# A change to a kernel

A Trainium2 kernel in Tile. Each change is traced through the code before it is run; then its result is given, and at the end why.

## The inputs

From the reference program:

~~~python
D_MODEL = 1024
BATCH = 1
SEQ = 256
DEPTH = 2
N_MIXERS = 2
N_HEADS = 8
HEAD_DIM = D_MODEL // N_HEADS
ATTN_WIDTH = N_HEADS * HEAD_DIM
BLOCK = 256
TOPK_BLOCKS = 3
QUERY_CHUNK = 32
CONV_WIDTH = 3
D_FF = int(math.ceil((8 * D_MODEL / 3) / 256) * 256)
N_ATTN_LAYERS = (DEPTH + 1) // 2
N_CONV_LAYERS = DEPTH // 2
EPS = 1e-6
kernel_name = "hybrid_moba_shortconv_adaln"
_drawn_inputs = setup_inputs
def setup_inputs(seed: int = 0) -> dict:
    key = jax.random.key(seed)
    ks = jax.random.split(key, 16)
    f32 = jnp.float32
    nrm = lambda k, shape, s: (jax.random.normal(k, shape, f32) * s)
    return {
        "x": nrm(ks[0], (BATCH, SEQ, D_MODEL), 1.0),
        "c": nrm(ks[1], (BATCH, D_MODEL), 1.0),
        "w_ada": nrm(ks[2], (DEPTH, D_MODEL, 6 * D_MODEL), 0.5 * D_MODEL ** -0.5),
        "b_ada": nrm(ks[3], (DEPTH, 6 * D_MODEL), 0.02),
        "norm_mix": 1.0 + nrm(ks[4], (DEPTH, D_MODEL), 0.02),
        "norm_ffn": 1.0 + nrm(ks[5], (DEPTH, D_MODEL), 0.02),
        "w_qkv": nrm(ks[6], (N_ATTN_LAYERS, D_MODEL, 3 * ATTN_WIDTH), D_MODEL ** -0.5),
        "w_o": nrm(ks[7], (N_ATTN_LAYERS, ATTN_WIDTH, D_MODEL), ATTN_WIDTH ** -0.5),
        "q_gain": 1.0 + nrm(ks[8], (N_ATTN_LAYERS, HEAD_DIM), 0.02),
        "k_gain": 1.0 + nrm(ks[9], (N_ATTN_LAYERS, HEAD_DIM), 0.02),
        "w_in": nrm(ks[10], (N_CONV_LAYERS, D_MODEL, 3 * D_MODEL), D_MODEL ** -0.5),
        "conv_w": nrm(ks[11], (N_CONV_LAYERS, CONV_WIDTH, D_MODEL), CONV_WIDTH ** -0.5),
        "w_out": nrm(ks[12], (N_CONV_LAYERS, D_MODEL, D_MODEL), D_MODEL ** -0.5),
        "w_gate_up": nrm(ks[13], (DEPTH, D_MODEL, 2 * D_FF), D_MODEL ** -0.5),
        "w_down": nrm(ks[14], (DEPTH, D_FF, D_MODEL), D_FF ** -0.5),
    }
def setup_inputs(seed=0):
    import zlib
    import numpy as np
    out = dict(_drawn_inputs(seed))
    spreads = {}
    factors = {'norm_mix': 4.619, 'norm_ffn': 6.491, 'q_gain': 8.0, 'k_gain': 8.0}
    for name, (base, spread) in spreads.items():
        noise = np.random.default_rng([zlib.crc32(name.encode()), seed]).standard_normal(out[name].shape)
        drawn = base * np.exp(spread * noise) if base else spread * noise
        out[name] = __import__('jax').numpy.asarray(drawn.astype(out[name].dtype))
    for name, factor in factors.items():
        out[name] = (out[name] * factor).astype(out[name].dtype)
    return out
~~~

## The kernel

This version passes the check below.

~~~python
from contextlib import ExitStack, nullcontext
import concourse.bass as bass
import concourse.tile as tile
from concourse import mybir
from concourse._compat import with_exitstack
from concourse.masks import make_identity
F32 = mybir.dt.float32
F32R = mybir.dt.float32r
BF16 = mybir.dt.bfloat16
AF = mybir.ActivationFunctionType
ALU = mybir.AluOpType
AX = mybir.AxisListType
P = 128
S = 256
D = 1024
KD = D // P
H = 8
HD = 128
DEPTH = 2
D_FF = 2816
KF = D_FF // P
CW = 256
EPS = 1e-6
MASKED = -1e30
SH_M, SC_M, G_M, SH_F, SC_F, G_F = range(6)
N_COLS = DEPTH * 48 + 58 + KD
@with_exitstack
def trunk_kernel(ctx: ExitStack, tc: tile.TileContext, out_in, x_t, cols_in, scale_in, shift_in, ada_in, qk_rows, kv_in,
                 o_in, in_in, gu_in, down_in, out_f):
    nc = tc.nc
    const = ctx.enter_context(tc.tile_pool(name="const", bufs=1))
    wpool = ctx.enter_context(tc.tile_pool(name="wpool", bufs=1))
    act = ctx.enter_context(tc.tile_pool(name="act", bufs=1))
    tmp = ctx.enter_context(tc.tile_pool(name="tmp", bufs=2))
    psum = ctx.enter_context(tc.tile_pool(name="psum", bufs=1, space=bass.MemoryType.PSUM))
    def ps_gemm(name):
        return psum.tile([P, 2, CW], F32, tag="gemm", name=name, bufs=4)
    def ps_misc(name):
        return psum.tile([P, 512], F32, tag="misc", name=name, bufs=2)
    def ps_alt2(name):
        return psum.tile([P, 2, CW], F32, tag="alt", name=name, bufs=2)
    def ps_alt(name):
        return psum.tile([P, 512], F32, tag="alt", name=name, bufs=2)
    cols = const.tile([P, N_COLS], F32, name="cols")
    nc.sync.dma_start(cols, cols_in)
    b_cols, v_cols, c_cols = cols[:, :DEPTH * 48], cols[:, DEPTH * 48:N_COLS - KD], cols[:, N_COLS - KD:]
    ident = const.tile([P, P], F32, name="ident")
    make_identity(nc, ident)
    one = const.tile([P, 1], F32, name="one")
    nc.vector.memset(one, 1.0)
    firsts = const.tile([P, 1], F32, name="firsts")
    nc.vector.memset(firsts, 0.0)
    for g in range(4):
        nc.vector.memset(firsts[32 * g:32 * g + 1], 1.0)
    inv_d = const.tile([P, 1], F32, name="inv_d")
    nc.vector.memset(inv_d, 1.0 / D)
    eps = const.tile([P, 1], F32, name="eps")
    nc.vector.memset(eps, EPS)
    causal = const.tile([P, P], F32, name="causal")
    nc.gpsimd.memset(causal, 0.0)
    nc.gpsimd.affine_select(out=causal, in_=causal, pattern=[[-1, P]], compare_op=ALU.is_ge, fill=MASKED, base=0,
                            channel_multiplier=1)
    mask_r = const.tile([P, P], F32R, name="mask_r")
    ident_r = const.tile([P, P], F32R, name="ident_r")
    sc = const.tile([P, KD], F32, name="sc")
    def load(src, n, name):
        wf = wpool.tile([P, 8, CW], F32, tag="wf", name=name, bufs=5)
        flat = wf.rearrange("p k c -> p (k c)")[:, :n]
        nc.sync.dma_start(flat, src)
        return flat
    lows, later = [], []
    def behind_of(ins):
        return tc.issue_after(ins) if ins is not None else nullcontext()
    def prep(src, nk, name, early=False, whole=False, hold=None):
        wf = load(src, nk * CW, "wf_" + name).rearrange("p (k c) -> p k c", c=CW)
        wh = wpool.tile([P, 8, CW], F32R, tag="wh", name="wh_" + name, bufs=3)
        wl = wpool.tile([P, 8, CW], F32R, tag="wl", name="wl_" + name, bufs=3)
        half = nk // 2
        for a, b in ((0, nk),) if whole else ((0, half), (half, nk)):
            def part(a=a, b=b):
                with tc.high_priority(400 if early and a == 0 else 0):
                    nc.scalar.activation(wh[:, a:b], wf[:, a:b], AF.Copy)
                    lows[:] = [nc.vector.tensor_sub(wl[:, a:b], wf[:, a:b], wh[:, a:b].bitcast(F32)).ins]
            if hold is None or a == 0:
                part()
            else:
                hold.append(part)
        return wh, wl
    mod = const.tile([P, DEPTH * 48], F32, name="mod")
    c_all = const.tile([P, D], F32, name="c_all")
    def ada_sum(dst, w, name):
        t = tmp.tile([P, D], F32, tag="prod", name="prod_" + name, bufs=1)
        nc.vector.scalar_tensor_tensor(t, w, 1.0, c_all, op0=ALU.mult, op1=ALU.mult, accum_out=dst)
    homes, behind, scaled = {}, [], []
    def landing(tag, n):
        t = both(tag, f"land_{tag}{n}")
        return [t[:, i, :2 * D] for i in range(2)]
    def at_home(pieces, tag):
        rooms = []
        for n, (_, *key) in enumerate(pieces):
            homes[tuple(key)] = (rooms, n, tag)
    def ada_piece(l, part, i):
        name = f"wa_{l}_{part}_{i}"
        if (l, part, i) in homes:
            rooms, n, tag = homes[l, part, i]
            if not rooms:
                rooms.extend(landing(tag, f"{l}{part}"))
            w = rooms[n % 2]
            nc.sync.dma_start(w, ada_in[l, part, i])
        else:
            w = load(ada_in[l, part, i], 2 * D, name)
        w = w.rearrange("p (n d) -> p n d", d=D)
        if (l, part, i) in homes:
            behind.append((l, part, i, w))
        else:
            last_shift = (l, part, i) == (0, SH_F, 3)
            with behind_of(lows[0] if (l, part) == (0, SH_F) else None), tc.high_priority(400 if last_shift else 0):
                ada_sums(l, part, i, w)
            ada_all_rows()
    SHARED = ((0, G_F), (1, SH_M), (1, SC_M), (1, G_M), (1, SC_F), (1, SH_F))
    def ada_sums(l, part, i, w):
        if (l, part) in SHARED:
            nc.vector.tensor_tensor(w, w, c_all.unsqueeze(1).to_broadcast([P, 2, D]), op=ALU.mult)
            scaled.append((l, part, i, w))
            return
        for n in range(2):
            ada_sum(mcol(l, part, 2 * i + n), w[:, n], f"{l}_{part}_{i}_{n}")
        ada_ends(l, part, i)
    def ada_rows(l, part, i, w):
        for n in range(2):
            nc.scalar.activation(w[:, n], w[:, n], AF.Copy, accum_out=mcol(l, part, 2 * i + n))
        ada_ends(l, part, i)
    def ada_all_rows():
        for args in scaled:
            ada_rows(*args)
        scaled.clear()
    def ada_ends(l, part, i):
        if i == 3:
            m = mod[:, l * 48 + part * KD:][:, :KD]
            nc.vector.tensor_add(m, m, b_cols[:, l * 48 + part * KD:][:, :KD])
            if part in (SC_M, SC_F):
                g = v_cols[:, (0 if part == SC_M else 16) + l * KD:][:, :KD]
                nc.vector.scalar_tensor_tensor(m, m, 1.0, g, op0=ALU.add, op1=ALU.mult)
    def mcol(l, part, k):
        i = l * 48 + part * KD + k
        return mod[:, i:i + 1]
    def ada_first(m):
        return tuple(wpool.tile([P, 8, CW], F32, tag="wf", name=f"wa0_{t}{m}", bufs=5)
                     .rearrange("p k c -> p (k c)").rearrange("p (n d) -> p n d", n=2) for t in ("sh", "sc"))
    def load_first(tiles, src, k):
        nc.sync.dma_start(tiles[:, k % 2], src[k])
    def first_rows(k, between=()):
        wf = wpool.tile([P, 8, CW], F32, tag="wf", name=f"wf_qk_{k}", bufs=5)
        flat = wf.rearrange("p k c -> p (k c)")
        n = D if k else D // 2
        nc.sync.dma_start(flat[:, :n], qk_rows[k][:, :n])
        for args in between:
            load_first(*args)
        nc.sync.dma_start(flat[:, n:D + D // 2], qk_rows[k][:, n:])
        return wf
    RAW = KD * (S + 2)
    def both(tag, name, dtype=F32):
        return act.tile([P, 2, {"a": KF * S + 16, "z": RAW, "h": KD * S}[tag]], dtype, tag=tag, name=name)
    def rows_of(t, nk):
        return t[:, :, :nk * S].rearrange("p c (k s) -> p c k s", s=S)
    def parts_of(t):
        return t[:, 0], t[:, 1]
    both("a", "first_a")
    xT = act.tile([P, KD, S], F32, name="xT")
    hs = parts_of(rows_of(both("h", "m0", F32R), KD))
    first_z = both("z", "first_z")
    x_tok = first_z[:, 0, :2 * D].rearrange("p (t d) -> p t d", d=D)
    for t in range(2):
        nc.sync.dma_start(x_tok[:, t], x_t[:, t])
    shifts, scales = ada_first(0)
    load_first(scales, scale_in, 0)
    load_first(shifts, shift_in, 0)
    wf = first_rows(0)
    qg = const.tile([P, 1], F32, name="qg")
    kg = v_cols[:, 57:58]
    def conv_col(j, k):
        return v_cols[:, 32 + j * KD + k:][:, :1]
    chunks = []
    def add(key, src, nk=KD):
        chunks.append(("w", key, src, nk))
    def ada(l, part):
        return [("a", l, part, i) for i in range(4)]
    def mix(adas, ws, skip=0):
        done = 0
        for i, w in enumerate(ws):
            chunks.append(w)
            want = (len(adas) * max(i + 1 - skip, 0)) // (len(ws) - skip)
            chunks.extend(adas[done:want])
            done = want
    def w(key, src, nk=KD):
        return ("w", key, src, nk)
    qkv = []
    for n, t in ((1, "k"), (2, "v")):
        for j in range(2 if t == "k" else 0, 4):
            qkv.append(w((t, j), kv_in[n * 4 + j - 6]))
    qkv += [w(("o", j), o_in[j]) for j in range(4)]
    adas = ada(0, G_M) + ada(0, SC_F) + ada(0, SH_F)
    for i, ch in enumerate(qkv):
        chunks.append(ch)
        chunks.extend(a for a, at in zip(adas, (2, 2, 2, 2, 4, 4, 4, 4, 7, 7, 8, 9)) if at == i)
    def ffn_chunks(l):
        gu, dn = [], []
        for j in range(KF // 2):
            gu.append(w(("g", l, j), gu_in[l, j]))
            gu.append(w(("u", l, j), gu_in[l, KF // 2 + j]))
        for j in range(4):
            for i, (a, n) in enumerate(((0, 8), (8, 8), (16, 6))):
                dn.append(w(("d", l, j, i), down_in[l, j][:, a * CW:(a + n) * CW], n))
        return gu, dn
    gu, dn = ffn_chunks(0)
    adas = ada(0, G_F) + ada(1, SH_M) + ada(1, SC_M)
    mix(adas, gu, 4)
    at_home(adas, "z")
    adas = ada(1, G_M) + ada(1, SC_F)
    mix(adas, dn)
    at_home(adas[2:], "h")
    cin = []
    for j in range(4):
        for n, t in ((1, "cg"), (2, "cu"), (0, "cb")):
            cin.append(w((t, j), in_in[n * 4 + j]))
    late = dict(zip((6, 8, 10, 12), ada(1, SH_F)))
    for i, ch in enumerate(cin + [w(("co", j), out_in[j]) for j in range(4)]):
        chunks.append(ch)
        if i in late:
            chunks.append(late[i])
    at_home(ada(1, SH_F), "a")
    gu, dn = ffn_chunks(1)
    mix(ada(1, G_F), gu, 4)
    at_home(ada(1, G_F), "z")
    mix([], dn)
    ready = {}
    pos = [0]
    order = [i for i, ch in enumerate(chunks) if ch[0] == "w"]
    place = {chunks[i][1]: n for n, i in enumerate(order)}
    AHEAD = 2
    first_two = [(t, l, 0) for t in "gu" for l in range(2)] + [("cg", 0), ("cu", 0)]
    def produce(upto, hold=None, put_off=False):
        while pos[0] < len(chunks) and pos[0] <= upto:
            ch = chunks[pos[0]]
            if ch[0] == "a":
                ada_piece(*ch[1:])
            else:
                due, behind[:] = list(behind), []
                ready[ch[1]] = prep(ch[2], ch[3], "_".join(map(str, ch[1])), ch[1] in first_two,
                                    in_one(*ch[1]), hold)
                def sums(due=due):
                    for args in due:
                        with behind_of(lows[0] if args[:3] == (0, G_F, 0) else None):
                            ada_sums(*args)
                    ada_all_rows()
                if hold is None and not put_off:
                    sums()
                else:
                    later.append(sums)
            pos[0] += 1
    def in_one(t, *at):
        return {"o": True, "g": 3 <= at[-1] < 10, "u": 3 <= at[-1] < 10, "d": len(at) > 1 and at[1] < 3,
                "cg": at[-1] >= 2, "cu": at[-1] >= 2, "cb": at[-1] >= 1}.get(t, False)
    def get(key, ahead=AHEAD):
        n = place[key]
        produce(order[min(n + ahead, len(order) - 1)])
        return ready.pop(key)
    def halves(t):
        return t.rearrange("p (a b) -> p a b" if len(t.shape) == 2 else "p o (a b) -> p o a b", a=2)
    def in_order(ps):
        return ps.rearrange("p (b a) -> p a b" if len(ps.shape) == 2 else "p o (b a) -> p o a b", a=2)
    def mm3(ps, lhs, rhs, first, last):
        (ah, al), (bh, bl) = lhs, (t.rearrange("p (a b) -> p b a", a=2) for t in rhs)
        ps = ps.rearrange("p (b a) -> p b a", a=2)
        nc.tensor.matmul(ps, ah, bh, start=first, stop=False, skip_group_check=True)
        nc.tensor.matmul(ps, ah, bl, start=False, stop=False, skip_group_check=True)
        nc.tensor.matmul(ps, al, bh, start=False, stop=last, skip_group_check=True)
    def feat_gemm(parts, xs, nk):
        xh, xl = xs
        for k in range(nk):
            for ps, (wh, wl) in parts:
                for o in range(2):
                    cs = slice(o * P, (o + 1) * P)
                    mm3(ps[:, o], (wh[:, k, cs], wl[:, k, cs]), (xh[:, k], xl[:, k]),
                        k == 0 and o == 0, k == nk - 1)
    def tok_gemm(parts, xs, nk, between={}):
        xh, xl = xs
        for k in range(nk):
            for fn, *args in between.get(k, ()):
                fn(*args)
            for ps, (wh, wl) in parts:
                for t in range(2):
                    ts = slice(t * P, (t + 1) * P)
                    mm3(ps[:, t], (xh[:, k, ts], xl[:, k, ts]), (wh[:, k], wl[:, k]),
                        k == 0 and t == 0, k == nk - 1)
    def raw_in(t, end):
        return tuple(f[:, end - RAW:end].rearrange("p (k s) -> p k s", s=S + 2) for f in parts_of(t))
    def rstd_rows(r, name):
        ps = ps_misc(name)
        for t in range(2):
            nc.tensor.transpose(ps[:, t * P:(t + 1) * P], r[:, t:t + 1].to_broadcast([P, P]), ident)
        return ps[:, :S]
    def modulated_tile(hs, l, sh, scl, rows, k, name):
        t = tmp.tile([P, S], F32, tag="t", name="t_" + name, bufs=3)
        nc.vector.scalar_tensor_tensor(t, xT[:, k], mcol(l, scl, k), rows, op0=ALU.mult, op1=ALU.mult)
        nc.scalar.activation(hs[0][:, k], t, AF.Identity, bias=mcol(l, sh, k))
        return nc.vector.scalar_tensor_tensor(hs[1][:, k], t, mcol(l, sh, k), hs[0][:, k].bitcast(F32),
                                              op0=ALU.add, op1=ALU.subtract).ins
    def modulated(l, sh, scl, rows, name):
        hs = rows_of(both("h", name, F32R), KD)
        for k in range(KD):
            last = modulated_tile(parts_of(hs), l, sh, scl, rows, k, f"{name}_{k}")
        return hs, last
    class Norm:
        def __init__(self, name, l, sh, scl, raw):
            self.name, self.n, self.l, self.sh, self.scl, self.raw = name, 0, l, sh, scl, raw
        def square(self, k):
            if k % 2:
                return
            sq = tmp.tile([P, 2, S], F32, tag="sq", name=f"sq_{self.name}_{k}", bufs=2)
            nc.scalar.activation(sq, xT[:, k:k + 2], AF.Square)
            if self.n == 0:
                self.sum = sq
            elif self.n == 1:
                s = tmp.tile([P, 2, S], F32, tag="tap", name=f"ss_{self.name}_{k}", bufs=1)
                nc.vector.tensor_add(s, self.sum, sq)
                self.sum = s
            else:
                nc.vector.tensor_add(self.sum, self.sum, sq)
            self.n += 1
            if self.n == KD // 2:
                nc.vector.tensor_add(self.sum[:, 0], self.sum[:, 0], self.sum[:, 1])
                self.sum = self.sum[:, 0]
        def operand(self, k):
            self.raw = self.raw() if callable(self.raw) else self.raw
            rh, rl = (t.rearrange("p k (a b) -> p k a b", a=2) for t in self.raw)
            a = mcol(self.l, self.scl, k)
            nc.scalar.activation(rh[:, k, :, :P], halves(xT[:, k]), AF.Copy, scale=a)
            self.last = nc.vector.scalar_tensor_tensor(rl[:, k, :, :P], halves(xT[:, k]), a, rh[:, k, :, :P].bitcast(F32),
                                                       op0=ALU.mult, op1=ALU.subtract).ins
            if k == (4 if self.sh == SH_F else 0):
                i = self.l * 48 + self.sh * KD
                sh = mod[:, i:i + KD].unsqueeze(2).to_broadcast([P, KD, 2])
                nc.scalar.activation(rh[:, :, :, P], sh, AF.Copy)
                nc.vector.tensor_sub(rl[:, :, :, P], sh, rh[:, :, :, P].bitcast(F32))
        def rstd(self):
            ps = ps_misc("ms_" + self.name)
            for t in range(2):
                ts = slice(t * P, (t + 1) * P)
                nc.tensor.matmul(ps[:, t:t + 1], self.sum[:, ts], inv_d, start=True, stop=True)
            sd = tmp.tile([P, 2], F32, tag="sd", name="sd_" + self.name)
            r = tmp.tile([P, 2], F32, tag="rs", name="rs_" + self.name)
            with tc.high_priority(400):
                nc.scalar.activation(sd, ps[:, :2], AF.Sqrt, bias=eps)
                last = nc.vector.reciprocal(r, sd).ins
            self.r = r
            return last
        def rows(self):
            rows = tmp.tile([P, S], F32, tag="rrow", name="rrow_" + self.name, bufs=1)
            rr = rstd_rows(self.r, "rr_" + self.name)
            with tc.high_priority(400):
                nc.scalar.activation(rows, rr, AF.Copy)
            return rows
    def mm2(ps, lhs, x, first, last):
        ah, al = lhs
        x = x.rearrange("p c (a b) -> p c b a", a=2)
        ps = ps.rearrange("p (c b a) -> p c b a", c=2, a=2)
        nc.tensor.matmul(ps, ah, x, start=first, stop=False, skip_group_check=True)
        nc.tensor.matmul(ps[:, 0], al, x[:, 0], start=False, stop=last, skip_group_check=True)
    def feat_gemm2(pss, w, x, nk):
        wh, wl = w
        for k in range(nk):
            for o in range(2):
                cs = slice(o * P, (o + 1) * P)
                mm2(pss[o], (wh[:, k, cs], wl[:, k, cs]), x[:, :, k], k == 0, k == nk - 1)
    def summed(pss, dst, name):
        for o in range(2):
            low = tmp.tile([P, S], F32, tag="t", name=f"low_{name}_{o}", bufs=3)
            nc.scalar.activation(halves(low), in_order(pss[o][:, S:]), AF.Copy)
            nc.vector.tensor_add(halves(dst[:, o]), in_order(pss[o][:, :S]), halves(low))
    def residual(ps, l, gate, k):
        x = halves(xT[:, k])
        for i in reversed(range(ps.shape[1] // S)):
            nc.vector.scalar_tensor_tensor(x, in_order(ps[:, i * S:(i + 1) * S]), mcol(l, gate, k), x, op0=ALU.mult,
                                           op1=ALU.add)
    def out_proj(keys, xs, l, gate, done, between={}, wide=False, first_two=False):
        groups = [[0, 1], [2], [3]] if first_two else [[j] for j in range(4)]
        for js in groups:
            tag, n = ("alt", 2) if first_two and js == [2] else ("gemm", 4)
            pss = {(j, o): psum.tile([P, 2 * S if wide else S], F32, tag=tag, name=f"op_{keys[j][0][0][0]}_{l}_{j}_{o}", bufs=n)
                   for j in js for o in range(2)}
            base = 0
            total = sum(nk for _, nk in keys[0])
            for i, (_, nk) in enumerate(keys[0]):
                ws = {j: get(keys[j][i][0]) for j in js}
                tiles = [(j, o, k) for j in js for o in range(2) for k in range(nk)]
                if js[0] == 0:
                    tiles.sort(key=lambda t: t[2])
                last = None
                for j, o, k in tiles:
                    if js[0] == 0 and k != last:
                        last = k
                        for fn, *args in between.get(k, ()):
                            fn(*args)
                    wh, wl = ws[j]
                    cs = slice(o * P, (o + 1) * P)
                    ws_k, first, last_k = (wh[:, k, cs], wl[:, k, cs]), base + k == 0, base + k == total - 1
                    if wide and not (base + k >= total - 2 and (j, o) == (3, 1)):
                        mm2(pss[j, o], ws_k, xs[:, :, base + k], first, last_k)
                    else:
                        mm3(pss[j, o][:, :S], ws_k, (xs[:, 0, base + k], xs[:, 1, base + k]), first, last_k)
                base += nk
            with tc.high_priority(400):
                ks = [[2 * j, 2 * j + 1] for j in js]
                pss = {2 * j + o: ps for (j, o), ps in pss.items()}
                for group in ks:
                    for k in group:
                        residual(pss[k], l, gate, k)
                    for fn in done:
                        for k in group:
                            fn(k)
    def split(dst, k, src, name, psum_src=False):
        nc.scalar.activation(dst[0][:, k], src, AF.Copy)
        nc.vector.tensor_sub(dst[1][:, k], src, dst[0][:, k].bitcast(F32))
    def raw_gemm(keys, norm, name):
        raw = norm.raw
        pss = [[psum.tile([P, S + 2], F32, tag=tag, name=f"raw_{name}_{i}{o}", bufs=n) for o in range(2)]
               for i, (tag, n) in enumerate((("gemm", 4), ("alt", 2)))]
        ws = [get(k, 0) for k in keys]
        held = []
        with behind_of(norm.last):
            produce(order[place[keys[-1]] + 1], held)
        for k in range(KD):
            if k == 3:
                with behind_of(lows[0]):
                    last = norm.rstd()
                with behind_of(last):
                    for fn in held:
                        fn()
                    produce(order[place[keys[-1]] + AHEAD], put_off=True)
            if k == 4:
                rows = norm.rows()
                with tc.high_priority(400):
                    hs, last = modulated(norm.l, norm.sh, norm.scl, rows, name)
                with behind_of(last):
                    for fn in later:
                        fn()
                    later.clear()
            for ps, (wh, wl) in zip(pss, ws):
                for o in range(2):
                    cs = slice(o * P, (o + 1) * P)
                    mm3(ps[o], (wh[:, k, cs], wl[:, k, cs]), (raw[0][:, k], raw[1][:, k]), k == 0, k == KD - 1)
        res = []
        for i, tag in enumerate("sa"):
            y = tmp.tile([P, 2, S], F32, tag=tag, name=f"rawy_{name}_{i}")
            b = tmp.tile([P, 2], F32, tag="rawb", name=f"rawb_{name}_{i}")
            for o in range(2):
                nc.vector.tensor_copy(b[:, o:o + 1], pss[i][o][:, S:S + 1])
                nc.vector.tensor_mul(halves(y[:, o]), in_order(pss[i][o][:, :S]), halves(rows))
            res.append((y, b))
        return res[0], res[1], hs
    def ffn(l, norm, av, done):
        for j in range(KF // 2):
            if j == 0:
                (s, bs), (a, ba), hs = raw_gemm([("g", l, j), ("u", l, j)], norm, f"f{l}")
                for o in range(2):
                    nc.scalar.activation(s[:, o], s[:, o], AF.Silu, bias=bs[:, o:o + 1])
                    nc.vector.scalar_tensor_tensor(a[:, o], a[:, o], ba[:, o:o + 1], s[:, o], op0=ALU.add,
                                                   op1=ALU.mult)
            else:
                s = tmp.tile([P, 2, S], F32, tag="s", name=f"s_{l}_{j}")
                a = tmp.tile([P, 2, S], F32, tag="a", name=f"a_{l}_{j}")
                if l == 1 or True:
                    pg = [psum.tile([P, 2 * S], F32, tag="gemm", name=f"pg_{l}_{j}_{o}", bufs=4) for o in range(2)]
                    feat_gemm2(pg, get(("g", l, j)), hs, KD)
                    summed(pg, s, f"g{l}{j}")
                    nc.scalar.activation(s, s, AF.Silu)
                else:
                    pg = ps_gemm(f"pg_{l}_{j}")
                    feat_gemm([(pg, get(("g", l, j)))], parts_of(hs), KD)
                    nc.scalar.activation(halves(s), in_order(pg), AF.Silu)
                if l == 1 or j > 3:
                    pu = [(ps_misc if j % 2 else ps_alt)(f"pu_{l}_{j}_{o}") for o in range(2)]
                    feat_gemm2(pu, get(("u", l, j)), hs, KD)
                    summed(pu, a, f"u{l}{j}")
                    nc.vector.tensor_mul(a, a, s)
                else:
                    pu = (ps_misc if j % 2 else ps_alt)(f"pu_{l}_{j}").rearrange("p (o s) -> p o s", s=S)
                    feat_gemm([(pu, get(("u", l, j)))], parts_of(hs), KD)
                    nc.vector.tensor_mul(halves(a), halves(s), in_order(pu))
            split(parts_of(av), slice(2 * j, 2 * j + 2), a, f"{l}_{j}")
        out_proj([[(("d", l, j, i), n) for i, n in enumerate((8, 8, 6))] for j in range(4)], av, l, G_F, done, wide=True)
    def mod_sums(w, name, room=ps_misc):
        n = w.shape[1]
        ps = room("mod_ps_" + name)[:, :n * P]
        for k in range(KD):
            g = 32 * (k % 4)
            nc.tensor.matmul(ps[g:g + 32].rearrange("p (n c) -> p n c", c=P), sc[:, k:k + 1].to_broadcast([P, 32]),
                             w[:, :, k * P:(k + 1) * P], start=k < 4, stop=k >= 4, skip_group_check=True,
                             tile_position=(0, g))
        y = tmp.tile([P, 2 * P], F32, tag="t", name="mod_y_" + name, bufs=3)[:, :n * P]
        nc.scalar.activation(y, ps, AF.Copy)
        return y
    def mod_columns(y, name):
        ps = ps_misc(f"mod_c_{name}")
        n = y.shape[1] // P
        for i in range(n):
            nc.tensor.matmul(ps[:, i:i + 1], y[:, i * P:(i + 1) * P], firsts, start=True, stop=True)
        return ps[:, :n]
    def shift_columns(y, k):
        ps = mod_columns(y, f"sh{k}")
        for n in range(ps.shape[1]):
            nc.scalar.activation(mcol(0, SH_M, k + n), ps[:, n:n + 1], AF.Identity,
                                 bias=b_cols[:, SH_M * KD + k + n:][:, :1])
    def scale_of(m, k, sums):
        nc.vector.scalar_tensor_tensor(m, sums, b_one[:, k:k + 1], v_cols[:, k:k + 1], op0=ALU.add, op1=ALU.mult)
    def scale_column(w, k):
        m = mcol(0, SC_M, k)
        ada_sum(m, w, f"sc{k}")
        scale_of(m, k, m)
    def normed(k):
        t = tmp.tile([P, S], F32, tag="t", name=f"t_m0_{k}", bufs=3)
        nc.vector.scalar_tensor_tensor(t, xT[:, k], mcol(0, SC_M, k), rows0, op0=ALU.mult, op1=ALU.mult)
        return t
    def w_high(wf, ops, a):
        nc.scalar.activation(ops[0][:, a:a + 2], wf[:, a:a + 2], AF.Copy)
    def w_low(wf, ops, a):
        wh, wl = ops
        nc.vector.tensor_sub(wl[:, a:a + 2], wf[:, a:a + 2], wh[:, a:a + 2].bitcast(F32))
    def w_operands(k, wf):
        ops = (wpool.tile([P, 8, CW], F32R, tag="wh", name=f"wh_qk_{k}", bufs=3),
               wpool.tile([P, 8, CW], F32R, tag="wl", name=f"wl_qk_{k}", bufs=3))
        w_high(wf, ops, 0)
        return ops
    def operands(k, t, wf, ops):
        nc.scalar.activation(hs[0][:, k], t, AF.Identity, bias=mcol(0, SH_M, k))
        w_low(wf, ops, 0)
        nc.vector.scalar_tensor_tensor(hs[1][:, k], t, mcol(0, SH_M, k), hs[0][:, k].bitcast(F32),
                                       op0=ALU.add, op1=ALU.subtract)
        for a in (2, 4):
            w_high(wf, ops, a)
            w_low(wf, ops, a)
    def first_products(k, ops, js):
        units = [(j, t) for j in js for t in range(2)]
        for g in [units[i:i + 4] for i in range(0, len(units), 4)]:
            for wi, hi in ((0, 0), (1, 0), (0, 1)):
                for j, t in g:
                    ts = slice(t * P, (t + 1) * P)
                    w, h = ops[wi], hs[hi]
                    lhs, rhs = (w[:, j, ts], h[:, k]) if j < 4 else (h[:, k, ts], w[:, j])
                    nc.tensor.matmul(accs[j][:, t].rearrange("p (b a) -> p b a", a=2), lhs,
                                     rhs.rearrange("p (a b) -> p b a", a=2), start=k == 0 and t == 0 and not wi and not hi,
                                     stop=k == KD - 1 and hi == 1, skip_group_check=True)
    def early_room(name):
        return psum.tile([P, 512], F32, tag="gemm", name=name, bufs=4)
    def keep_warm(n):
        ps = ps_misc("warm")
        for _ in range(n):
            nc.tensor.matmul(ps[:, :2 * P].rearrange("p (n c) -> p n c", c=P), ident_r,
                             ident_r.unsqueeze(1).to_broadcast([P, 2, P]), start=True, stop=True, skip_group_check=True)
    def turn_x(i, room):
        ps = room(f"xT_{i}").rearrange("p (k s) -> p k s", s=S)
        for k in range(2):
            for t in range(2):
                nc.tensor.transpose(ps[:, k, t * P:(t + 1) * P], x_tok[:, t, (2 * i + k) * P:][:, :P], ident)
        return ps
    with tc.manual_schedule(engines={mybir.EngineType.PE, mybir.EngineType.DVE, mybir.EngineType.Activation}):
        nc.vector.tensor_copy(ident_r, ident)
        nc.vector.tensor_copy(mask_r, causal)
        std = const.tile([P, 2], F32, name="std0")
        nc.scalar.activation(std[:, :1], eps, AF.Silu)
        keep_warm(4)
        nc.scalar.activation(sc, c_cols, AF.Silu)
        nc.scalar.activation(std[:, :1], eps, AF.Sqrt)
        b_one = const.tile([P, KD], F32, name="b_one")
        nc.vector.tensor_scalar(b_one, b_cols[:, SC_M * KD:][:, :KD], 1.0, None, op0=ALU.add)
        nc.vector.tensor_scalar(qg, v_cols[:, 56:57], HD ** -0.5, None, op0=ALU.mult)
        c_ps = [ps_alt(f"c_ps_{i}") for i in range(2)]
        for k in range(KD):
            nc.tensor.matmul(c_ps[k // 4][:, k % 4 * P:][:, :P], sc[:, k:k + 1].to_broadcast([P, P]), ident, start=True,
                             stop=True)
        keep_warm(6)
        sq = first_z[:, 1]
        ssq = const.tile([P, 2], F32, name="ssq0")
        nc.scalar.activation(sq[:, :D], x_tok[:, 0], AF.Square, accum_out=ssq[:, 0:1])
        nc.vector.scalar_tensor_tensor(sq[:, D:2 * D], x_tok[:, 1], 1.0, x_tok[:, 1], op0=ALU.mult, op1=ALU.mult,
                                       accum_out=ssq[:, 1:2])
        for i in range(2):
            nc.scalar.activation(c_all[:, i * 512:(i + 1) * 512], c_ps[i], AF.Copy)
        nc.scalar.activation(std, ssq, AF.Sqrt, bias=eps, scale=1.0 / D)
        rstd0 = const.tile([P, 2], F32, name="rstd0")
        nc.vector.reciprocal(rstd0, std)
        x_ps = turn_x(0, ps_alt)
        nc.vector.tensor_copy(xT[:, 0:2], x_ps)
        y = mod_sums(scales[:, 0:1], "sc0")
        rr0 = rstd_rows(rstd0, "rr_0")
        rows0 = tmp.tile([P, S], F32, tag="rrow", name="rows0", bufs=1)
        nc.scalar.activation(rows0, rr0, AF.Copy)
        ps = mod_columns(y, "sc0")
        scale_of(mcol(0, SC_M, 0), 0, ps)
        y = mod_sums(shifts[:, 0:1], "sh0", early_room)
        x_ps = turn_x(1, ps_alt)
        t = normed(0)
        nc.vector.tensor_copy(xT[:, 2:4], x_ps)
        ops = w_operands(0, wf)
        shift_columns(y, 0)
        x_ps = [turn_x(i, ps_alt) for i in (2, 3)]
        operands(0, t, wf, ops)
        for i in range(2):
            nc.scalar.activation(xT[:, 4 + 2 * i:6 + 2 * i], x_ps[i], AF.Copy)
        accs = [ps_gemm(f"pq_{j}") for j in range(4)] + [ps_alt2(f"pk_{j}") for j in range(2)]
        for k in range(KD):
            n = k + 1
            if n < KD:
                early = []
                if n % 2 == 0:
                    shifts, scales = ada_first(n // 2)
                    load_first(shifts, shift_in, n)
                    load_first(shifts, shift_in, n + 1)
                    early = [(scales, scale_in, n + 1)]
                elif n == 1:
                    load_first(shifts, shift_in, 1)
                    load_first(scales, scale_in, 1)
                if n % 2 == 0:
                    load_first(scales, scale_in, n)
                wf = first_rows(n, early)
            ja, jb = ((2, 4), (3, 5), (2, 4), (0, 2))[min(k, 3)]
            sums = n < KD and (n == 1 or n % 2 == 0)
            first_products(k, ops, range(0, ja))
            if sums:
                y = mod_sums(shifts[:, 1:2] if n == 1 else shifts, f"sh{n}")
            if n < KD:
                scale_column(scales[:, n % 2], n)
            first_products(k, ops, range(ja, jb))
            if n < KD:
                ops_n = w_operands(n, wf)
                if sums:
                    shift_columns(y, n)
                t = normed(n)
            first_products(k, ops, range(jb, 6))
            if n < KD:
                operands(n, t, wf, ops_n)
                ops = ops_n
    qkvp = both("a", "qkvp")
    qT = qkvp[:, 0, :2 * H * S].rearrange("p (a h s) -> p a h s", a=2, h=H)
    vp = qkvp[:, 1, :2 * D + H * 3 * P]
    v_sb = vp[:, :2 * D].rearrange("p (t d) -> p t d", d=D)
    probs = vp[:, 2 * D:].rearrange("p (h s) -> p h s", s=3 * P)
    rq = const.tile([P, 2, 2, 4], F32, name="rq")
    def tok_rstd(dst, src, name):
        ss = tmp.tile([P, 4], F32, tag="ss", name="ss_" + name)
        for t in range(2):
            for h in range(2):
                sq = tmp.tile([P, HD], F32, tag="sqh", name=f"sqh_{name}_{t}{h}")
                nc.scalar.activation(sq, src[:, t, h * HD:(h + 1) * HD], AF.Square,
                                     accum_out=ss[:, 2 * t + h:2 * t + h + 1])
        sd = tmp.tile([P, 4], F32, tag="sd4", name="sd_" + name)
        nc.scalar.activation(sd, ss, AF.Sqrt, bias=eps, scale=1.0 / HD)
        nc.vector.reciprocal(dst, sd)
    turned, prob = {}, {}
    q_sq = {}
    def q_features(j, src):
        q_sq[j] = tmp.tile([P, 2, CW], F32, tag="s", name=f"qsq_{j}")
        nc.scalar.activation(halves(q_sq[j]), in_order(src), AF.Square)
        nc.vector.tensor_scalar(halves(qT[:, 0, 2 * j:2 * j + 2]), in_order(src), qg, None, op0=ALU.mult)
    def q_sums(ps, a):
        for g in range(4):
            nc.tensor.matmul(ps[32 * g:32 * g + 32, a], one.to_broadcast([P, 32]), q_sq[2 * a + g // 2][:, g % 2],
                             start=True, stop=True, skip_group_check=True, tile_position=(0, 32 * g))
    def q_rstd(src):
        y = tmp.tile([P, 2, S], F32, tag="s", name="q_y")
        nc.scalar.activation(y, src, AF.Copy)
        ps = ps_misc("q_cols")
        for a in range(2):
            for t in range(2):
                nc.tensor.transpose(ps[:, (2 * a + t) * P:][:, :P], y[:, a, t * P:(t + 1) * P], ident)
        sd = tmp.tile([P, 2, 2, 4], F32, tag="sdq", name="sd_q", bufs=1)
        nc.scalar.activation(sd, ps.rearrange("p (a t g r) -> p a t g r", a=2, t=2, r=32)[:, :, :, :, 0], AF.Sqrt,
                             bias=eps, scale=1.0 / HD)
        nc.vector.reciprocal(rq, sd)
    def to_features(j, src):
        tk = tmp.tile([P, 2, CW], F32, tag="s", name=f"tk_{j}")
        rk = tmp.tile([P, 4], F32, tag="rk", name=f"rk_{j}")
        tok_rstd(rk, src, f"{j}")
        for t in range(2):
            for h in range(2):
                cs = slice(h * HD, (h + 1) * HD)
                nc.scalar.activation(tk[:, t, cs], src[:, t, cs], AF.Copy, scale=rk[:, 2 * t + h:2 * t + h + 1])
        turned[j] = tk
    def turn(j):
        tk = turned.pop(j)
        pt = ps_misc(f"pt_{j}")
        for h in range(2):
            for t in range(2):
                nc.tensor.transpose(pt[:, h * S + t * P:][:, :P], tk[:, t, h * HD:(h + 1) * HD], ident)
        nc.scalar.activation(qT[:, 1, 2 * j:2 * j + 2], pt.rearrange("p (h s) -> p h s", s=S), AF.Copy, scale=kg)
    def softmax(h):
        q, k = qT[:, 0, h], qT[:, 1, h]
        ps = ps_alt(f"s_{h}")
        nc.tensor.matmul(ps[:, 0:P], q[:, 0:P], k[:, 0:P], start=True, stop=False, skip_group_check=True)
        nc.tensor.matmul(ps[:, P:3 * P], q[:, P:S], k, start=False, stop=False, skip_group_check=True)
        nc.tensor.matmul(ps.rearrange("p (t q) -> p t q", t=2)[:, :, :P], ident_r,
                         mask_r.unsqueeze(1).to_broadcast([P, 2, P]), start=False, stop=True, skip_group_check=True)
        mx = tmp.tile([P, 2], F32, tag="mx", name=f"mx_{h}")
        nb = tmp.tile([P, 2], F32, tag="nb", name=f"nb_{h}")
        sums = tmp.tile([P, 2], F32, tag="sums", name=f"sums_{h}")
        rs = tmp.tile([P, 2], F32, tag="rsm", name=f"rsm_{h}")
        pr = tmp.tile([P, 3 * P], F32, tag="a", name=f"pr_{h}")
        spans = (slice(0, P), slice(P, 3 * P))
        for t, sp in enumerate(spans):
            nc.vector.reduce_max(mx[:, t:t + 1], ps[:, sp], axis=AX.X)
        r = rq[:, h // 4, :, h % 4]
        nc.vector.scalar_tensor_tensor(nb, mx, -1.0, r, op0=ALU.mult, op1=ALU.mult)
        for t, sp in enumerate(spans):
            nc.scalar.activation(pr[:, sp], ps[:, sp], AF.Exp, bias=nb[:, t:t + 1], scale=r[:, t:t + 1],
                                 accum_out=sums[:, t:t + 1])
        nc.vector.reciprocal(rs, sums)
        for t, sp in enumerate(spans):
            nc.scalar.activation(pr[:, sp], pr[:, sp], AF.Copy, scale=rs[:, t:t + 1])
        prob[h] = pr
    def turn_probs(h):
        pr = prob.pop(h)
        pt = ps_misc(f"prt_{h}")
        for i in range(3):
            nc.tensor.transpose(pt[:, i * P:(i + 1) * P], pr[:, i * P:(i + 1) * P], ident)
        nc.scalar.activation(probs[:, h], pt[:, :3 * P], AF.Copy)
    ov = rows_of(both("z", "ov", F32R), KD)
    def mix_values(h):
        po = ps_misc(f"po_{h}")
        cs = slice(h * HD, (h + 1) * HD)
        nc.tensor.matmul(po[:, :S], v_sb[:, 0, cs], probs[:, h, :S], start=True, stop=False)
        nc.tensor.matmul(po[:, P:S], v_sb[:, 1, cs], probs[:, h, S:], start=False, stop=True)
        split(parts_of(ov), h, po[:, :S], f"o{h}")
    ahead = get(("k", 2))
    for j in range(3):
        q_features(j, accs[j])
    q_ps = ps_misc("q_sums").rearrange("p (a s) -> p a s", s=S)
    q_sums(q_ps, 0)
    q_features(3, accs[3])
    q_sums(q_ps, 1)
    q_rstd(q_ps)
    for j in range(2):
        to_features(j, accs[4 + j])
    plan = {}
    points = [[2, 3], [2, 7], [3, 3], [3, 7], [4, 3], [4, 7], [5, 3], [5, 6], [6, 0], [6, 3], [6, 5]]
    plan[0, 4] = [(turn, 0)]
    for i, at in enumerate(points):
        plan[tuple(at)] = [(fn, n) for fn, n, ok in ((mix_values, i - 3, 0 <= i - 3), (turn_probs, i - 2, 0 <= i - 2 < 8),
                                                     (turn, i + 1, i < 3), (softmax, i, i < 8)) if ok]
    def between(g):
        return {k: plan[g, k] for k in range(KD) if (g, k) in plan}
    for j in range(2, 4):
        pk = ps_gemm(f"pk_{j}")
        tok_gemm([(pk, ahead if j == 2 else get(("k", j)))], hs, KD, between(j - 2))
        to_features(j, pk)
    for j in range(4):
        pv = ps_gemm(f"pv_{j}")
        tok_gemm([(pv, get(("v", j)))], hs, KD, between(2 + j))
        nc.scalar.activation(v_sb[:, :, j * CW:(j + 1) * CW], pv, AF.Copy)
    av = both("a", "a0", F32R)
    n0 = Norm("n0", 0, SH_F, SC_F, raw_in(av, KF * S))
    av = rows_of(av, KF)
    out_proj([[(("o", j), KD)] for j in range(4)], ov, 0, G_M, (n0.square, n0.operand), between(6),
             first_two=True)
    zv = []
    def zv_room():
        t = both("z", "zv", F32R)
        zv.append(rows_of(t, KD))
        return raw_in(t, RAW)
    n1 = Norm("n1", 1, SH_M, SC_M, zv_room)
    ffn(0, n0, av, (n1.square, n1.operand))
    ups = [act.tile([P, 2, S + 2], F32, tag=f"up{i}", name=f"up{i}") for i in range(2)]
    for u in ups:
        nc.vector.memset(u[:, :, 0:2], 0.0)
    for j in range(4):
        up = ups[j % 2]
        if j == 0:
            (cg, bc), (cu, bu), hs = raw_gemm([("cg", j), ("cu", j)], n1, "m1")
            for o in range(2):
                nc.scalar.activation(cg[:, o], cg[:, o], AF.Identity, bias=bc[:, o:o + 1])
                nc.vector.scalar_tensor_tensor(up[:, o, 2:], cu[:, o], bu[:, o:o + 1], cg[:, o], op0=ALU.add,
                                               op1=ALU.mult)
        else:
            pc = [psum.tile([P, 2 * S], F32, tag="gemm", name=f"pc_{j}_{o}", bufs=4) for o in range(2)]
            feat_gemm2(pc, get(("cg", j)), hs, KD)
            cg = tmp.tile([P, 2, S], F32, tag="s", name=f"cg_{j}")
            summed(pc, cg, f"cg{j}")
            pu = ps_gemm(f"pu_{j}")
            feat_gemm([(pu, get(("cu", j)))], parts_of(hs), KD)
            with tc.high_priority(400):
                nc.vector.tensor_mul(halves(up[:, :, 2:]), halves(cg), in_order(pu))
        pb = (ps_alt2 if j else ps_gemm)(f"pb_{j}")
        feat_gemm([(pb, get(("cb", j)))], parts_of(hs), KD)
        y = tmp.tile([P, 2, S], F32, tag="a", name=f"y_{j}")
        with tc.high_priority(400):
            for o in range(2):
                k = 2 * j + o
                nc.scalar.activation(y[:, o], up[:, o, 0:S], AF.Copy, scale=conv_col(0, k))
            y1 = tmp.tile([P, 2, S], F32, tag="tap", name=f"tap_{j}", bufs=1)
            for o in range(2):
                nc.scalar.activation(y1[:, o], up[:, o, 1:1 + S], AF.Copy, scale=conv_col(1, 2 * j + o))
            for o in range(2):
                nc.scalar.activation(up[:, o, 2:], up[:, o, 2:], AF.Copy, scale=conv_col(2, 2 * j + o))
            nc.vector.tensor_add(y, y, y1)
            nc.vector.tensor_add(y, y, up[:, :, 2:])
        z = tmp.tile([P, 2, S], F32, tag="s", name=f"z_{j}")
        with tc.high_priority(400):
            nc.vector.tensor_mul(halves(z), halves(y), in_order(pb))
            split(parts_of(zv[0]), slice(2 * j, 2 * j + 2), z, f"z{j}")
    av = both("a", "a1", F32R)
    n2 = Norm("n2", 1, SH_F, SC_F, raw_in(av, KF * S))
    av = rows_of(av, KF)
    out_proj([[(("co", j), KD)] for j in range(4)], zv[0], 1, G_M, (n2.square, n2.operand), wide=True)
    def store(k):
        if k >= KD - 2:
            nc.sync.dma_start(out_f[:, k], xT[:, k])
        elif k % 2:
            nc.sync.dma_start(out_f[:, k - 1:k + 1], xT[:, k - 1:k + 1])
    ffn(1, n2, av, (store,))
def _lay_out(inputs):
    import numpy as np
    a = {k: np.asarray(v) for k, v in inputs.items()}
    def feats(v):
        return v.reshape(-1, P).T
    def chunks(w):
        k, j = w.shape[0] // P, w.shape[1] // CW
        return w.reshape(k, P, j, CW).transpose(2, 1, 0, 3).reshape(j, P, k * CW)
    ada = a["w_ada"].reshape(DEPTH, D, 6, KD, P)
    turned = ada.transpose(0, 2, 3, 4, 1)
    qkv = a["w_qkv"][0]
    halved = qkv.reshape(D, -1, CW // 2, 2).transpose(0, 1, 3, 2).reshape(D, -1)
    qkv = np.concatenate([qkv[:, :D], halved[:, D:]], axis=1)
    def sums(part):
        return ada[0, :, part].reshape(KD, P, KD, P).transpose(2, 1, 0, 3).reshape(KD, P, D)
    return {
        "out": chunks(a["w_out"][0]),
        "x_tok": a["x"][0].reshape(2, P, D).transpose(1, 0, 2),
        "cols": np.concatenate([feats(a[n]) for n in ("b_ada", "norm_mix", "norm_ffn", "conv_w", "q_gain", "k_gain", "c")],
                               axis=1),
        "scale": np.concatenate([sums(SC_M)[:1], turned[0, SC_M, 1:]]),
        "shift": sums(SH_M),
        "ada": turned.reshape(DEPTH, 6, 4, 2, P, D).transpose(0, 1, 2, 4, 3, 5).reshape(DEPTH, 6, 4, P, 2 * D),
        "qk_rows": qkv[:, :D + D // 2].reshape(KD, P, D + D // 2),
        "kv": chunks(qkv[:, D + D // 2:]),
        "o": chunks(a["w_o"][0]),
        "in": chunks(a["w_in"][0]),
        "gate_up": np.stack([chunks(w) for w in a["w_gate_up"]]),
        "down": np.stack([chunks(w) for w in a["w_down"]]),
    }
def kernel(**inputs):
    import numpy as _np
    import concourse.bacc as _bacc
    import concourse.tile as _tile
    from concourse import mybir as _mybir
    from concourse.bass_utils import run_bass_kernel_spmd as _run
    nc = _bacc.Bacc("TRN2", target_bir_lowering=False, num_devices=1)
    arrays, args = {}, []
    for name, a in _lay_out(inputs).items():
        a = _np.ascontiguousarray(a)
        arrays[f"in_{name}_dram"] = a
        args.append(nc.dram_tensor(f"in_{name}_dram", a.shape, _mybir.dt.from_np(a.dtype), kind="ExternalInput").ap())
    args.append(nc.dram_tensor("out_0_dram", (P, KD, S), _mybir.dt.from_np(_np.dtype("float32")),
                               kind="ExternalOutput").ap())
    with _tile.TileContext(nc) as tc:
        trunk_kernel(tc, *args)
    r = _run(nc, [arrays], core_ids=[0])
    return _np.ascontiguousarray(r.results[0]["out_0_dram"].transpose(2, 1, 0).reshape(1, S, D))
~~~

## The check

Each version is built for the chip and then run in the instruction-level simulator with its race detector on. The run must end, and the outputs must be finite and agree with the reference within bounds. A version can fail by a data race, a semaphore race, a deadlock, NaN or inf, wrong values, a read of memory that it has not written, or a refusal by the build. The simulator fills memory that was never written with NaN and refuses most reads of bytes that still belong to an earlier tile. Tile gives a tile its slot at its first write; tiles of one tag take their slots in the order in which the code first writes them, while other ready work may be reordered; a deadlock over slots is found when the kernel is built. The race detector takes semaphore waits and drains, with what follows from them, as order. Queue order serves between TensorE's matmuls and transposes, except in the row-tile case below; on another engine it does not order a compute instruction's write after an earlier compute instruction's read, whatever the distance. It also counts as data races, when nothing orders them, two engines on one PSUM bank and 32-partition quadrant, reads included; two matmuls from different row tiles of one tiling mode into one bank and quadrant; and two Pool instructions in which different Q7 cores both read or both write the same 16 partitions, the cores being counted from each operand's start partition. A wait on an engine's compute instruction covers its earlier compute instructions. Most reads of SBUF or PSUM bytes last written under another tensor's name are refused, padding included.

## Change 1, to the kernel above

~~~diff
--- before.py
+++ after.py
@@ -338,7 +338,7 @@
             nc.scalar.activation(rh[:, k, :, :P], halves(xT[:, k]), AF.Copy, scale=a)
             self.last = nc.vector.scalar_tensor_tensor(rl[:, k, :, :P], halves(xT[:, k]), a, rh[:, k, :, :P].bitcast(F32),
                                                        op0=ALU.mult, op1=ALU.subtract).ins
-            if k == (4 if self.sh == SH_F else 0):
+            if k == (0 if self.sh != SH_F else 4 if self.l else 3):
                 i = self.l * 48 + self.sh * KD
                 sh = mod[:, i:i + KD].unsqueeze(2).to_broadcast([P, KD, 2])
                 nc.scalar.activation(rh[:, :, :, P], sh, AF.Copy)
~~~

### Trace

1. The diff has one hunk, in `Norm.operand`. The trip that writes the shift column of the raw operand changes from `4 if self.sh == SH_F else 0` to `0 if self.sh != SH_F else 4 if self.l else 3`. It touches the moment at which `mod[:, i:i + KD]` (8 columns) is read and at which column P (and P+1 of the pair layout) of `rh` and `rl` is written, in the tags "a" and "z". No shape, PSUM bank, pool tag or engine changes.

2. Which norms are affected?
   - `n1 = Norm("n1", 1, SH_M, ...)` has `sh != SH_F`, so it stays at 0.
   - `n2 = Norm("n2", 1, SH_F, ...)` has `l` = 1, so it stays at 4.
   - `n0 = Norm("n0", 0, SH_F, ...)` has `l` = 0, so it moves from 4 to 3.

   Only n0 differs.

3. Are the operands still legal? The same ScalarE copy and VectorE subtract run on the same SBUF views, `sh` broadcast to [P, 8, 2] and `rh[:, :, :, P]`. The destination already has its slot at `operand(0)`. Legality and space close here.

4. Who writes the eight columns read by n0? `i = 0*48 + 3*8 = 24`, so the columns are mod[:, 24:32]. They come from `ada_piece(0, SH_F, 0..3)`. The pair is neither in `homes` nor in `SHARED`, so `ada_sums` runs at once: piece p writes columns 24+2p and 25+2p through `accum_out=dst`. At piece 3, `ada_ends` adds `b_cols` to all eight. Columns 30 and 31 are first written by piece 3.

5. Where do these pieces stand in `chunks`? The `qkv` list is k2, k3, v0, v1, v2, v3, o0, o1, o2, o3, with indices 0 to 9. The `at` tuple is (2,2,2,2,4,4,4,4,7,7,8,9), and its last four entries belong to SH_F: pieces 0 and 1 follow o1, piece 2 follows o2, and piece 3 follows o3. The next weight in `order` is number 10, `("g",0,0)`, after piece 3.

6. When is each piece traced? `get(key)` calls `produce(order[n + 2])`, which stops after that weight.
   - First trips: `get(("k",2))` reaches v0.
   - Middle: `get(("v",3))` has n = 5 and reaches o1, so no SH_F piece is traced.
   - `get(("o",0))`, n = 6, reaches o2: pieces 0 and 1 are traced.
   - `get(("o",1))`, n = 7, reaches o3: piece 2 is traced and piece 3 is not.
   - `get(("o",2))`, n = 8, reaches `("g",0,0)`: piece 3 is traced.

7. When does `operand(3)` run relative to these? `out_proj(..., first_two=True)` has `groups = [[0, 1], [2], [3]]`. For js = [0, 1], `ws` gets o0 and o1. The `between(6)` calls are only `mix_values` and `turn_probs`, which do not call `produce`. Then `ks = [[0, 1], [2, 3]]` and `for fn in done` runs `operand` for 0, 1, 2 and 3. Only afterwards does the group [2] call `get(("o",2))`. The old trip, k = 4, lay in group [2], after piece 3 was traced. The new trip, k = 3, lies in group [0, 1], before it.

8. Could a dependency still make the read follow piece 3? Tile builds its edges from the access history in the order of tracing. At the read, only the writes to columns 24 to 29 are on record. The later writes to columns 30 and 31 become writes after a read and must come behind it. High priority on the last shift cannot invert that. Nothing earlier fills `mod`: it is a `const` tile with no memset, and its other writers use other columns. The read therefore takes columns 30 and 31 before anything has written them, and columns 24 to 29 without their bias.

9. What follows downstream? `rh[:, 6:8, :, P]` and the matching `rl` would receive the NaN fill. `raw_gemm` multiplies those columns into `bs` and `ba`, which bias the first Silu and product. The missing bias alone would also disturb values, but that comes later.

10. Slots and semaphores: no tile is added and the first writes keep their order, so a slot cycle is unlikely. The two engines' reads of `mod` are tracked as before.

11. Forecast: the fault is certain on every schedule, since program order alone puts the read ahead of the writer. The first thing met is the ScalarE copy reading never-written bytes of `mod`. NaN in the output and missing-bias values rank behind it as consequences.

Verdict before the run: it reads memory that it has not written, or goes out of bounds (chance of passing: 3 in 100).

### Result

The version read memory that it had not written, or went out of bounds.

~~~text
RuntimeError: Attempt to read data for sbuf tensor mod_97 (id: 16) accessed memory that's partially uninitialized
~~~

## Trying a fix

Steps 6 to 8 found this fault. The message's `mod_97` (id 16) is `mod`; "partially uninitialized" fits columns 30 and 31 of `mod[:, 24:32]`. Piece 3 of `ada(0, SH_F)` must be traced before `operand(3)`, so its place 9 becomes 8, ahead of `("o", 3)`.

~~~diff
--- before.py
+++ after.py
@@ -203,5 +203,5 @@
     for i, ch in enumerate(qkv):
         chunks.append(ch)
-        chunks.extend(a for a, at in zip(adas, (2, 2, 2, 2, 4, 4, 4, 4, 7, 7, 8, 9)) if at == i)
+        chunks.extend(a for a, at in zip(adas, (2, 2, 2, 2, 4, 4, 4, 4, 7, 7, 8, 8)) if at == i)
     def ffn_chunks(l):
         gu, dn = [], []
~~~

`get(("o", 1))` produces up to o3, so pieces 2 and 3, with `ada_ends`, are traced before group [0, 1] calls `operand(3)`. All eight columns then carry their bias. Tag "wf" keeps five slots and the same number of tiles; only piece 3 and o3 swap. Piece 3 now follows o2's subtract, which needs no later matmul, so a slot cycle is unlikely. Chance of passing: 90 in 100.

The patched version passed the check.

The run confirms that the patched version builds and passes the check; it was not run on a chip. The patch cures the fault: `ada_ends` for `(0, SH_F)` is now traced before `operand(3)`, and the new trip 3 is kept. It gives up the earlier place of o3, whose load and split now stand behind piece 3. How near the slots came to a cycle is not shown by a pass.

## Why change 1 failed

A read depends only on writes traced before it, and `produce` stops at the weight it was asked for: an `ada` piece placed behind that weight stays untraced, whatever its priority. Before the change, k = 4 lay in group [2], after `get(("o", 2))` had gone on to `("g", 0, 0)`.

A chip would be harmed by the code's own order (not run): two columns of stale bytes and six without `b_cols` would enter the shift columns of n0's raw operand.

The trace in hindsight. The forecast was right, and steps 6 to 8 decided it. One side remark in step 1 is false: "and P+1 of the pair layout". The row of S + 2 = 258 splits into two halves of 129, so the shift sits at index P = 128 of each half, raw columns 128 and 257. The same step's tags "a" and "z" are too wide: only n0's write moves, and n0's raw operand lies in tag "a" alone. The message settles that the unwritten read comes first, while its reader is likely the ScalarE copy, since no instruction is named. The missing bias of columns 24 to 29 was never reached.

To carry over. When a read is moved to an earlier trip, and its writers are traced by a prefetch routine, list which pieces the last `get` before the new trip has produced, and check every column, final bias included.
